# A change to a kernel

A Trainium2 kernel in Tile for eight cores. Each change is traced through the code before it is run; then its result is given, and at the end why.

## The inputs

From the reference program:

~~~python
D_MODEL = 1024
BATCH = 1
SEQ = 512
DEPTH = 2
GRID_W = 64
CTX_LEN = 256
N_BRANCH = 3
BRANCH_W = D_MODEL // 2
CONV_K = 31
DN_HEADS = 4
DN_HEAD_K = BRANCH_W // DN_HEADS
DN_HEAD_V = BRANCH_W // DN_HEADS
DN_CHUNK = 64
SHORT_K = 3
DA_HEADS = 4
DA_HEAD = BRANCH_W // (2 * DA_HEADS)
ROPE_BASE = 10000.0
Q_BLOCK = 128
RMS_EPS = 1e-6
LN_EPS = 1e-5
IN_WIDTHS = (BRANCH_W, BRANCH_W, BRANCH_W,
             BRANCH_W, BRANCH_W, BRANCH_W, BRANCH_W,
             2 * DN_HEADS, 2 * DN_HEADS,
             BRANCH_W, BRANCH_W, BRANCH_W, BRANCH_W,
             N_BRANCH * D_MODEL)
IN_SPLITS = tuple(sum(IN_WIDTHS[:i + 1]) for i in range(len(IN_WIDTHS) - 1))
N_IN = sum(IN_WIDTHS)
kernel_name = 'hybrid_conv_deltanet_diffattn_prefix_dit'
_drawn_inputs = setup_float32
def setup_float32(seed: int = 0) -> dict:
    key = jax.random.key(0)
    ks = jax.random.split(key, 24)
    f32 = jnp.float32
    nrm = lambda k, shape, s: jax.random.normal(k, shape, f32) * s
    dt = jnp.exp(jax.random.uniform(ks[11], (DEPTH, 2, DN_HEADS), f32, math.log(0.001), math.log(0.1)))
    return {
        'x': nrm(ks[0], (BATCH, SEQ, D_MODEL), 1.0),
        'c': nrm(ks[1], (BATCH, D_MODEL), 1.0),
        'ctx': nrm(ks[2], (BATCH, CTX_LEN, D_MODEL), 1.0),
        'c_ctx': nrm(ks[3], (D_MODEL,), 1.0),
        'w_ada': nrm(ks[4], (DEPTH, D_MODEL, 3 * D_MODEL), 0.5 * D_MODEL ** -0.5),
        'b_ada': nrm(ks[5], (DEPTH, 3 * D_MODEL), 0.01),
        'norm_g': 1.0 + nrm(ks[6], (DEPTH, D_MODEL), 0.02),
        'w_in': nrm(ks[7], (DEPTH, D_MODEL, N_IN), D_MODEL ** -0.5),
        'conv_w': nrm(ks[8], (DEPTH, CONV_K, BRANCH_W), CONV_K ** -0.5),
        'conv_b': nrm(ks[9], (DEPTH, BRANCH_W), 0.01),
        'conv_ln_g': 1.0 + nrm(ks[10], (DEPTH, BRANCH_W), 0.02),
        'conv_ln_b': nrm(ks[12], (DEPTH, BRANCH_W), 0.01),
        'dn_conv_w': nrm(ks[13], (DEPTH, SHORT_K, 3 * BRANCH_W), SHORT_K ** -0.5),
        'dn_a_log': jnp.log(jax.random.uniform(ks[14], (DEPTH, 2, DN_HEADS), f32, 1.0, 16.0)),
        'dn_dt_bias': dt + jnp.log(-jnp.expm1(-dt)),
        'dn_norm_g': 1.0 + nrm(ks[15], (DEPTH, DN_HEAD_V), 0.02),
        'da_q_norm_g': 1.0 + nrm(ks[16], (DEPTH, DA_HEAD), 0.02),
        'da_k_norm_g': 1.0 + nrm(ks[17], (DEPTH, DA_HEAD), 0.02),
        'da_lambda': nrm(ks[18], (DEPTH, 4, DA_HEAD), 0.1),
        'da_subln_g': 1.0 + nrm(ks[19], (DEPTH, 2 * DA_HEAD), 0.02),
        'w_branch': nrm(ks[20], (DEPTH, N_BRANCH, BRANCH_W, D_MODEL), BRANCH_W ** -0.5),
        'w_out': nrm(ks[21], (DEPTH, D_MODEL, D_MODEL), D_MODEL ** -0.5),
    }
def setup_float32(seed=0):
    import zlib
    import numpy as np
    out = dict(_drawn_inputs(seed))
    spreads = {}
    factors = {'b_ada': 5.97,
     'norm_g': 8.0,
     'conv_b': 8.0,
     'conv_ln_g': 8.0,
     'conv_ln_b': 8.0,
     'dn_norm_g': 8.0,
     'da_q_norm_g': 8.0,
     'da_k_norm_g': 8.0,
     'da_lambda': 4.456,
     'da_subln_g': 8.0}
    for name, (base, spread) in spreads.items():
        noise = np.random.default_rng([zlib.crc32(name.encode()), seed]).standard_normal(out[name].shape)
        drawn = base * np.exp(spread * noise) if base else spread * noise
        out[name] = jnp.asarray(drawn.astype(out[name].dtype))
    for name, factor in factors.items():
        out[name] = (out[name] * factor).astype(out[name].dtype)
    return out
def setup_inputs():
    return {k: jnp.asarray(v).astype(jnp.bfloat16) for k, v in setup_float32(0).items()}
~~~

## The kernel

This version passes the check below. Parts that the changes do not touch are left out, as marked.

~~~python
import math
import ml_dtypes
import numpy as np
import concourse.bass as bass
import concourse.tile as tile
from concourse import mybir
AF = mybir.ActivationFunctionType
ALU = mybir.AluOpType
F32 = mybir.dt.float32
BF = mybir.dt.bfloat16
H = mybir.dt.float16
I32 = mybir.dt.int32
LN2 = math.log(2.0)
P = 128
GROUP = [list(range(8))]
EPS = 1e-6
LN_EPS = 1e-5
BIG = -1.0e9
GS = ((0, 2, 256), (2, 4, 512))
PADOFF = (0, 258)
# ... lines 21 to 28 left out
def _host_consts():
# ... lines 30 to 49 left out
    for lv in range(7):
# ... lines 51 to 61 left out
    cb = np.concatenate([eye] + masks + [rt, eye64, ind2], axis=1).astype(bf)
# ... lines 63 to 69 left out
def kernel(tc, ins, outs):
# ... lines 71 to 74 left out
    cb_d = nc.inline_tensor(cb_np, name="cbst")
    cs_d = nc.inline_tensor(cs_np, name="rope")
    pid = nc.partition_id()
    sdir = pid % 2
    head = pid // 2
    import contextlib
    st = contextlib.ExitStack()
    with st:
        cp = st.enter_context(tc.sbuf_pool(name="const", bufs=1))
        wp = st.enter_context(tc.sbuf_pool(name="weights", bufs=1))
        ap = st.enter_context(tc.sbuf_pool(name="acts", bufs=1))
        sp = st.enter_context(tc.sbuf_pool(name="small", bufs=2))
        pp = st.enter_context(tc.psum_pool(name="ps", bufs=4))
        def psum(name):
            return pp.tile([P, 512], F32, name=name, tag="ps")
        def psumb(name):
            return pp.tile([P, 512], F32, name=name, tag="po", bufs=2)
        def psumc(name):
            return pp.tile([P, 512], F32, name=name, tag="pc", bufs=2)
        def psum_bf(name, dt=BF):
            return pp.tile([P, 1024], dt, name=name, tag="ps")
        V, A, G = nc.vector, nc.scalar, nc.gpsimd
        xin = ap.tile([96, 1024], BF, name="xin", tag="e1")
# ... lines 98 to 142 stand in the diff
        pr1 = cp.tile([22, P], BF, name="pr1")
        nc.sync.dma_start(
            out=pr1[0:18, :],
            in_=ins["dn_conv_w"].rearrange("l t (b x) -> (l t b) x", b=3)[:, bass.ds(head * 128, 128)],
        )
        alog = cp.tile([P, 2, 16], BF, name="alog")
# ... lines 149 to 151 left out
        pr2 = cp.tile([100, 64], BF, name="pr2")
        nc.sync.dma_start(out=pr2[0:62, :], in_=ins["conv_w"].rearrange("l k c -> (l k) c")[:, bass.ds(pid * 64, 64)])
        nc.sync.dma_start(out=pr2[62:64, :], in_=ins["da_q_norm_g"][:, :])
        nc.sync.dma_start(out=pr2[64:66, :], in_=ins["da_k_norm_g"][:, :])
        nc.sync.dma_start(out=pr2[66:68, :], in_=ins["conv_b"][:, bass.ds(pid * 64, 64)])
        nc.sync.dma_start(out=pr2[68:84, :], in_=ins["conv_ln_g"].rearrange("l (r p) -> (l r) p", p=64))
# ... lines 158 to 170 stand in the diff
            for n, nm in ((0, "wbc"), (2, "wba"), (1, "wbd")):
                t = wp.tile([P, 4, 1024], BF, name=f"{nm}{l}", tag=nm)
                dmas.append(nc.sync.dma_start(out=t[:], in_=ins["w_branch"][l, n].rearrange("(k p) n -> p k n", p=P)))
                d[nm] = t
            t = wp.tile([P, 8, 1024], BF, name=f"wo{l}", tag="wo")
# ... lines 176 to 189 stand in the diff
        identf = cp.tile([P, P], F32, name="identf")
        V.tensor_copy(identf[:], ident)
        onesf = cp.tile([P, P], F32, name="onesf")
        G.memset(onesf[:], 1.0)
        ones = cp.tile([P, P], BF, name="ones")
        G.memset(ones[:], 1.0)
# ... lines 196 to 199 left out
        def rsq(dst, src, scale, eps, name):
            p, w = src.shape[0], src.shape[1]
            xv = sp.tile([p, w], F32, name=f"rx{name}", bufs=1)
            iv = sp.tile([p, w], I32, name=f"ri{name}", bufs=1)
            V.tensor_scalar(xv[:], src, scale, eps, ALU.mult, ALU.add)
            V.tensor_scalar(iv[:], xv[:].bitcast(I32), 1, None, ALU.logical_shift_right)
            V.tensor_scalar(dst.bitcast(I32), iv[:], -1, 0x5F3759DF, ALU.mult, ALU.add)
            t = iv[:].bitcast(F32)
            for _ in range(2):
                V.tensor_tensor(t, dst, dst, ALU.mult)
                V.scalar_tensor_tensor(t, t, -0.5, xv[:], ALU.mult, ALU.mult)
                V.scalar_tensor_tensor(dst, t, 1.5, dst, ALU.add, ALU.mult)
# ... lines 212 to 261 left out
        xres = cp.tile([96, 1024], F32, name="xres")
        G.tensor_copy(xres[:], xin[:])
        ss = cp.tile([96, 4], F32, name="ss")
        for half in range(2):
            junk = sp.tile([96, 512], BF, name="junk", bufs=1)
            A.activation(junk[:], xin[:, half * 512 : half * 512 + 512], AF.Square, accum_out=ss[:, half : half + 1])
        def params():
            ps1 = psum_bf("ps_p1")
            nc.tensor.transpose(ps1[:, 0:22], pr1[:], ident[0:22, 0:22])
            nc.tensor.transpose(ps1[0:64, 32:132], pr2[:], ident[0:100, 0:100])
            V.tensor_copy(dnw[:].rearrange("p a -> p a"), ps1[:, 0:18])
            V.tensor_scalar(ogf[:, 0, :], ps1[:, 18:20], 0.5, None, ALU.mult)
            for l in range(2):
# ... lines 275 to 281 stand in the diff
                V.tensor_copy(cw[64 * ei : 64 * ei + 64, :, eo, p0 : p0 + n_], cwv[:, :, k0 : k0 + 2 * n_ - 1 : 2])
            for l in range(2):
                V.tensor_copy(dtb[:, l : l + 1], alog[:, 1, bass.ds(sdir * 4 + head + 8 * l, 1)])
# ... lines 285 to 290 stand in the diff
            V.tensor_tensor(lamp[:], lt[:, :, 0, :], lt[:, :, 1, :], ALU.mult)
            V.tensor_reduce(lams[:], lamp[:], mybir.AxisListType.X, ALU.add)
            A.activation(lams[:], lams[:], AF.Exp)
            for l in range(2):
                V.tensor_tensor(neglam[:, l : l + 1], lams[:, 2 * l + 1 : 2 * l + 2], lams[:, 2 * l : 2 * l + 1], ALU.subtract)
                V.tensor_scalar(neglam[:, l : l + 1], neglam[:, l : l + 1], -lam_init[l], None, ALU.add)
        lam_init = [0.8 - 0.6 * math.exp(-0.3 * l) for l in range(2)]
# ... lines 298 to 304 stand in the diff
        dtb = cp.tile([P, 2], F32, name="dtb")
        nega = cp.tile([P, 2], F32, name="nega")
        neglam = cp.tile([P, 2], F32, name="neglam")
        ident16 = cp.tile([P, P], H, name="ident16")
        rotf = cp.tile([P, P], F32, name="rotf")
        trif = cp.tile([P, P], F32, name="trif")
        def build_diag(l):
            dgs = cp.tile([P, 9, P], BF, name=f"dgs{l}", tag="dgs")
            dgc = cp.tile([P, 16, 128], BF, name=f"dgc{l}", tag="dgc")
# ... lines 314 to 327 left out
        pads = []
        for nm in ("k", "q", "v"):
# ... lines 330 to 332 left out
        CW0, CW1 = 15, 15 + 256 + 30
        cpad = cp.tile([P, 256 + 512 + 64], H, name="cpad")
        G.memset(cpad[:], 0.0)
        Wb = W
        for l in range(2):
            last = l == 1
            Wl = Wb[l]
            xg = [1] if last else [0, 1]
            tk = 64 if last else 96
            t0 = 32 if last else 0
            def tv(g):
                return slice(64, 96) if g == 0 else slice(0, 64)
            ada, hA = ADA[l]
            V.tensor_tensor(ss[:, 2:3], ss[:, 0:1], ss[:, 1:2], ALU.add)
            rx = sp.tile([96, 1], F32, name="rx")
            rsq(rx[:], ss[:, 2:3], 1.0 / 1024, EPS, "x")
# ... lines 349 to 351 left out
            with tc.collective(replica_groups=GROUP, shared_outs=[t[:] for tt in hT for t in tt], sems=4) as cc:
# ... lines 353 to 359 stand in the diff
                        nc.tensor.transpose(ps_h[:, kk * 96 : kk * 96 + 96], xn[:, kk * 128 : kk * 128 + 128], identf[0:96, 0:96])
                    phv = ps_h[:, 0:384].rearrange("p (k t) -> p k t", k=4)
                    for g in (1, 0):
                        v = 1 - g
                        hm = sp.tile([P, 4, TN[g]], F32, name=f"hm{g}", bufs=1)
# ... lines 365 to 373 left out
            if l == 0:
                V.tensor_copy(ident16[:], ident)
                V.tensor_copy(rotf[:], rotm)
                V.tensor_copy(trif[:], tri)
# ... lines 378 to 386 stand in the diff
                    first_mm = nc.tensor.matmul(
                        ps[0 : m1 - m0, 0:n], w[:, k, m0:m1], hmov(g, k), start=k == 0, stop=k == 7
                    )
                    mm_log.append(first_mm)
                return ps
# ... lines 392 to 435 stand in the diff
            sqq = ap.tile([P, 768], BF, name="sqq", tag="sqq")
            qlo = 256 if last else 0
            V.tensor_tensor(sqq[:, qlo:768], qT[:, qlo:768], qT[:, qlo:768], ALU.mult)
            for c in range(6):
                nc.tensor.matmul(
                    ps_s[:, 16 + 2 * c : 18 + 2 * c], bd[64:66, c * 128 : (c + 1) * 128], identf[64:66, 64:66], start=True, stop=True
# ... lines 442 to 474 left out
            gr = sp.tile([P, 3, 6], F32, name="gr")
# ... lines 476 to 488 left out
            V.scalar_tensor_tensor(colb[:], lr[:, 0:6], -0.5, cum[:, 0, :], ALU.mult, ALU.subtract)
            ex = sp.tile([P, 4, 6], F32, name="ex")
            V.tensor_tensor(ex[:, 0, :], gr[:, 2, :], cum[:, 0, :], ALU.add)
            V.tensor_tensor(ex[:, 1, :], colb[:], cum[:, 1, :], ALU.add)
            V.tensor_scalar(ex[:, 2, :], spl[:, 0, :], -1.0, -math.log(2.0), ALU.mult, ALU.add)
# ... lines 494 to 501 stand in the diff
            VK = ap.tile([P, 6, 256], H, name="VK", tag="xr")
            Kd = ap.tile([P, 6, P], H, name="Kd")
            def rows(g, r, name, mask=None):
                c0, nch, n = GS[g]
                ps = psum(name)
# ... lines 507 to 516 left out
            for g in (0, 1):
# ... lines 518 to 552 left out
                ps_kt = psum_bf("ps_kt", H)
                ps_vt = psum_bf("ps_vt", H)
                for ci in range(nch):
                    cs_ = slice((c0 + ci) * 128, (c0 + ci + 1) * 128)
                    nc.tensor.transpose(ps_kt[:, ci * 128 : (ci + 1) * 128], kT[:, cs_], ident16[:])
                    nc.tensor.transpose(ps_vt[:, ci * 128 : (ci + 1) * 128], vT[:, cs_], ident16[:])
                def scale(o, ps, r):
                    V.tensor_tensor(
                        o,
                        ps[:, 0:n].rearrange("p (c i) -> p c i", c=nch),
# ... lines 563 to 606 stand in the diff
            Qg = ap.tile([P, 6, P], H, name="Qg", tag="sqq")
            def pos(c):
                return sdir * (1 - 2 * c) + c if c < 2 else sdir * (7 - 2 * c) + c
            for c2 in range(3):
# ... lines 611 to 619 stand in the diff
                ps_b = psum("ps_b")
                for ci in range(nch):
                    c = c0 + ci
                    nc.tensor.matmul(ps_mm[:, ci * 128 : (ci + 1) * 128], UW[:, c, 128:256], Kd[:, c], start=True, stop=True)
                    nc.tensor.matmul(ps_b[:, ci * 128 : (ci + 1) * 128], Kd[:, c], UW[:, c, 0:128], start=True, stop=True)
# ... lines 625 to 633 left out
            for g in xg:
                c0, nch, n = GS[g]
                ps_q = psum("ps_q")
                for ci in range(nch):
                    c = c0 + ci
                    nc.tensor.matmul(ps_q[:, ci * 128 : (ci + 1) * 128], UW[:, c, 128:256], PT[:, c], start=True, stop=True)
                V.tensor_tensor(
                    Qg[:, c0 : c0 + nch].rearrange("p c i -> p (c i)"), qe[:, c0 * 128 : c0 * 128 + n], ps_q[:, 0:n], ALU.subtract
# ... lines 642 to 659 stand in the diff
                c0, nch, n = GS[g]
                ps_o = psum("ps_o")
                for ci in range(nch):
                    c = c0 + ci
                    o = ps_o[:, ci * 128 : (ci + 1) * 128]
# ... lines 665 to 706 stand in the diff
            av = ap.tile([P, 6, P], H, name="av")
            ps_as = psumb("ps_as")
            sqa = ap.tile([P, 768], BF, name="sqa")
            qkraw = ap.tile([P, 768], F32, name="qkraw")
# ... lines 711 to 717 stand in the diff
                    nc.tensor.matmul(ps_as[:, 2 * c : 2 * c + 2], sqa[:, c * 128 : (c + 1) * 128], ind2, start=True, stop=True)
            ra = sp.tile([P, 12], F32, name="ra")
            rsq(ra[:], ps_as[:, 0:12], 1.0 / 64, EPS, "a")
            rah = sp.tile([P, 12], BF, name="rah")
# ... lines 722 to 755 left out
                        nc.tensor.matmul(ps_v[:, ci * 128 : (ci + 1) * 128], lh, Wl["av"][:, k, :], start=k == 0, stop=k == 7)
                A.copy(av[:, c0 : c0 + nch], ps_v[:, 0:n].rearrange("p (c i) -> p c i", c=nch))
            oas = ap.tile([P, 8, tk], H, name=f"oas{l}", tag="dqT")
            oar = ap.tile([P, 8, tk], H, name=f"oar{l}", tag="oar")
            for g in xg:
# ... lines 761 to 770 left out
                nm = sp.tile([P, 4], BF, name="nm")
# ... lines 772 to 788 left out
                for kt in range(nk):
                    nc.tensor.matmul(ps_av[:, 0:n], av[:, kt], pT[:, kt, :], start=kt == 0, stop=kt == nk - 1)
                ps_su = psumb("ps_su")
                for ci in range(nch):
                    for kt in range(nk):
# ... lines 794 to 810 stand in the diff
                    oas[:, :, tv(g)],
# ... lines 812 to 817 stand in the diff
                        inc = cc.remote_dma_broadcast_einops(o[:], s_[:], remote_sem=cc.sems[i], rearrange=pat)
                        cc.wait_inc(cc.sems[i], inc, acquire=[o[:]])
            m = ap.tile([P, 8, tk], F32, name=f"m{l}", tag="qkraw")
            mb = ap.tile([P, 8, tk], H, name=f"mb{l}", tag="mb")
            grv = gr[:].rearrange("p r j t -> p (r j) t")
            def branch(n, y, w, alloc, first, final):
                for half in range(2):
                    ps = alloc("ps_br")
# ... lines 826 to 838 left out
                    if not first:
                        V.tensor_tensor(mb[:, half * 4 : half * 4 + 4] if final else mh, mh, pm[:], ALU.add)
            def headnorm(o, zog, name, alloc):
                sq = ap.tile([P, 4, tk], BF, name=f"sqh{name}{l}", tag="sqh")
                V.tensor_tensor(sq[:], o[:], o[:], ALU.mult)
                ps = alloc("ps_hn")
# ... lines 845 to 856 stand in the diff
                return y
            a2a(
                (
                    (czr, czs, "R p S a t -> S p R a t"),
                    (zr, zs, "R p S t -> S p R t"),
# ... lines 862 to 882 left out
            cy = ap.tile([64, 8, tk], F32, name=f"cy{l}", tag="bd")
# ... lines 884 to 889 left out
            yc = ap.tile([P, 4, tk], H, name=f"yc{l}", tag="yc")
            for e in range(2):
                V.scalar_tensor_tensor(
                    yc[64 * e : 64 * e + 64], cy[:].rearrange("p (h s) t -> p h s t", s=2)[:, :, e, :], 0.25,
# ... lines 894 to 908 stand in the diff
            V.scalar_tensor_tensor(oa[:], oav[:, :, 1, :], neglam[:, l : l + 1], oav[:, :, 0, :], ALU.mult, ALU.add)
# ... lines 910 to 940 left out
~~~

## The check

Each version is built for the chip and then run in the instruction-level simulator with its race detector on. The run must end, and the outputs must be finite and agree with the reference within bounds. A version can fail by a data race, a semaphore race, a deadlock, NaN or inf, wrong values, a read of memory that it has not written, or a refusal by the build. The simulator fills memory that was never written with NaN and refuses most reads of bytes that still belong to an earlier tile. Tile gives a tile its slot at its first write; tiles of one tag take their slots in the order in which the code first writes them, while other ready work may be reordered; a deadlock over slots is found when the kernel is built. The race detector takes semaphore waits and drains, with what follows from them, as order. Queue order serves between TensorE's matmuls and transposes, except in the row-tile case below; on another engine it does not order a compute instruction's write after an earlier compute instruction's read, whatever the distance. It also counts as data races, when nothing orders them, two engines on one PSUM bank and 32-partition quadrant, reads included; two matmuls from different row tiles of one tiling mode into one bank and quadrant; and two Pool instructions in which different Q7 cores both read or both write the same 16 partitions, the cores being counted from each operand's start partition. A wait on an engine's compute instruction covers its earlier compute instructions. Most reads of SBUF or PSUM bytes last written under another tensor's name are refused, padding included.

## Change 1, to the kernel above

~~~diff
--- before.py
+++ after.py
@@ -98,45 +98,54 @@
         vr = cp.tile([38, P], BF, name="vr")
         cb = cp.tile([P, cb_np.shape[1]], BF, name="cb")
         wada0 = ap.tile([P, 8, 384], BF, name="wada0", tag="pT1")
+        nc.scalar.dma_start(out=cb[:, 0:128], in_=cb_d[:, 0:128])
         nc.sync.dma_start(out=vr[0:8, :], in_=ins["c"][0].rearrange("(k p) -> k p", p=P))
-        nc.scalar.dma_start(out=cb[:, 0:128], in_=cb_d[:, 0:128])
-        nc.sync.dma_start(out=vr[8:16, :], in_=ins["c_ctx"].rearrange("(k p) -> k p", p=P))
+        nc.scalar.dma_start(out=vr[8:16, :], in_=ins["c_ctx"].rearrange("(k p) -> k p", p=P))
+        nc.sync.dma_start(out=vr[16:32, :], in_=ins["norm_g"].rearrange("l (k p) -> (l k) p", p=P))
+        nc.scalar.dma_start(out=vr[32:38, :], in_=ins["b_ada"].rearrange("l (j p) -> (l j) p", p=P))
+        nc.sync.dma_start(out=wada0[:], in_=ins["w_ada"][0].rearrange("(k p) n -> p k n", p=P))
         nc.scalar.dma_start(out=xin[0:64, :], in_=ins["x"][0])
-        nc.sync.dma_start(out=xin[64:96, :], in_=ins["ctx"][0])
-        nc.scalar.dma_start(out=vr[16:32, :], in_=ins["norm_g"].rearrange("l (k p) -> (l k) p", p=P))
-        nc.sync.dma_start(out=wada0[:], in_=ins["w_ada"][0].rearrange("(k p) n -> p k n", p=P))
-        nc.scalar.dma_start(out=vr[32:38, :], in_=ins["b_ada"].rearrange("l (j p) -> (l j) p", p=P))
+        nc.scalar.dma_start(out=xin[64:96, :], in_=ins["ctx"][0])
         ident = cb[:, 0:128]
         negmask = [cb[:, 128 * (1 + l) : 128 * (2 + l)] for l in range(7)]
         rotm = cb[:, 1024:1152]
         eye64 = cb[:, 1152:1216]
         ind2 = cb[:, 1216:1218]
-        W = []
         w_in = ins["w_in"]
-        def load_win(l):
-            d = {}
-            def sl(name, ncols, parts):
+        def gated(dmas, after):
+            for i in dmas:
+                tc.add_manual_dep(
+                    i.ins, after.ins.name,
+                    mybir.DependencyInfo(mybir.DependencyClass.Sync, mybir.DependencyReason.DATA), reason="load later",
+                )
+        def load_win(l, names, d):
+            parts = {
+                "dk": [(head * 128 + 2048, 128)],
+                "cz": [(pid * 64 + 1024, 64), (sdir * 4 + head + 3584, 1), (sdir * 4 + head + 3592, 1)],
+                "dq": [(head * 128 + 1536, 128)],
+                "dv": [(head * 128 + 2560, 128)],
+                "qk": [(pid * 64 + 3600, 64), (pid * 64 + 4112, 64)],
+                "av": [(head * 128 + 4624, 128)],
+                "vg": [(pid * 64, 64), (pid * 64 + 512, 64)],
+                "z": [(head * 128 + sdir * 2064 + 3072, 128)],
+                "ga": [(pid * 384 + 5648, 384)],
+            }
+            dmas = []
+            for name in names:
+                ncols = sum(n for _, n in parts[name])
                 t = wp.tile([P, 8, ncols], BF, name=f"w{name}{l}", tag=f"w{name}")
                 o = 0
-                for off, n in parts:
-                    nc.sync.dma_start(
+                for off, n in parts[name]:
+                    dmas.append(nc.sync.dma_start(
                         out=t[:, :, o : o + n],
                         in_=w_in[l, :, bass.ds(off, n)].rearrange("(k p) n -> p k n", p=P),
                         allow_slow_non_contiguous=n < 4,
-                    )
+                    ))
                     o += n
                 d[name] = t
-            sl("dk", 128, [(head * 128 + 2048, 128)])
-            sl("cz", 66, [(pid * 64 + 1024, 64), (sdir * 4 + head + 3584, 1), (sdir * 4 + head + 3592, 1)])
-            sl("dq", 128, [(head * 128 + 1536, 128)])
-            sl("dv", 128, [(head * 128 + 2560, 128)])
-            sl("qk", 128, [(pid * 64 + 3600, 64), (pid * 64 + 4112, 64)])
-            sl("av", 128, [(head * 128 + 4624, 128)])
-            sl("vg", 128, [(pid * 64, 64), (pid * 64 + 512, 64)])
-            sl("z", 128, [(head * 128 + sdir * 2064 + 3072, 128)])
-            sl("ga", 384, [(pid * 384 + 5648, 384)])
-            return d
-        W.append(load_win(0))
+            return dmas
+        W = [{}, {}]
+        load_win(0, ["dk"], W[0])
         dirc = cp.tile([P, 384], BF, name="dircs")
         nc.sync.dma_start(out=dirc[:], in_=dirc_d[bass.ds(sdir * 128, 128), :])
         tri, capP, capA = dirc[:, 0:128], dirc[:, 128:256], dirc[:, 256:384]
@@ -158,13 +167,18 @@
         nc.sync.dma_start(out=pr2[84:100, :], in_=ins["conv_ln_b"].rearrange("l (r p) -> (l r) p", p=64))
         nc.sync.dma_start(out=pr1[18:20, :], in_=ins["dn_norm_g"][:, :])
         nc.sync.dma_start(out=pr1[20:22, :], in_=ins["da_subln_g"][:, :])
+        load_win(0, ["dq"], W[0])
         rope = cp.tile([P, 1024], F32, name="ropec")
-        nc.sync.dma_start(out=rope[:], in_=cs_d[:, :])
-        lamt = ap.tile([P, 2, 4, 64], BF, name="lamt", tag="sqk")
-        nc.sync.dma_start(out=lamt[:], in_=ins["da_lambda"][:, :, :].flatten().partition_broadcast(P).rearrange("p (l a c) -> p l a c", l=2, a=4))
+        lamt = ap.tile([P, 2, 4, 64], BF, name="lamt", tag="oar")
         wada1 = [ap.tile([P, 4, 384], BF, name=f"wada1{i}", tag=("UW", "czr")[i]) for i in range(2)]
-        for i in range(2):
-            nc.sync.dma_start(out=wada1[i][:], in_=ins["w_ada"][1, 512 * i : 512 * i + 512].rearrange("(k p) n -> p k n", p=P))
+        def load_rest():
+            ds_ = [nc.sync.dma_start(out=lamt[:], in_=ins["da_lambda"][:, :, :].flatten().partition_broadcast(P).rearrange("p (l a c) -> p l a c", l=2, a=4))]
+            ds_ += load_win(0, ["cz", "dv", "qk"], W[0])
+            ds_.append(nc.sync.dma_start(out=rope[:], in_=cs_d[:, :]))
+            ds_ += load_win(0, ["av", "vg", "z", "ga"], W[0])
+            for i in range(2):
+                ds_.append(nc.sync.dma_start(out=wada1[i][:], in_=ins["w_ada"][1, 512 * i : 512 * i + 512].rearrange("(k p) n -> p k n", p=P)))
+            return ds_
         def load_merge(l, after=None):
             d = {}
             dmas = []
@@ -176,14 +190,8 @@
             dmas.append(nc.sync.dma_start(out=t[:], in_=ins["w_out"][l].rearrange("(k p) n -> p k n", p=P)))
             d["wo"] = t
             if after is not None:
-                for i in dmas:
-                    tc.add_manual_dep(
-                        i.ins, after.ins.name,
-                        mybir.DependencyInfo(mybir.DependencyClass.Sync, mybir.DependencyReason.DATA), reason="load later",
-                    )
+                gated(dmas, after)
             return d
-        W[0].update(load_merge(0))
-        W.append(load_win(1))
         warm = cp.tile([1, 1], F32, name="warm")
         V.memset(warm[:], 0.0)
         A.activation(warm[:], warm[:], AF.Exp)
@@ -275,7 +283,8 @@
                 V.tensor_scalar(ogf[:, 1, l : l + 1], ps1[:, 20 + l : 21 + l], 0.5 * (1.0 - lam_init[l]), None, ALU.mult)
             V.tensor_scalar(qkgf[0:64, :], ps1[0:64, 94:96], 0.125, None, ALU.mult)
             V.tensor_copy(qkgf[64:128, :], ps1[0:64, 96:98])
-            V.tensor_copy(cvbf[:], ps1[0:64, 98:100])
+            V.tensor_copy(cvbf[0:64, :], ps1[0:64, 98:100])
+            V.tensor_copy(cvbf[64:128, :], ps1[0:64, 98:100])
             V.tensor_copy(lng[:].rearrange("p a l r -> p (a l r)"), ps1[0:64, 100:132])
             cwv = ps1[0:64, 32:94].rearrange("p (l k) -> p l k", l=2)
             for ei, eo, k0, n_, p0 in ((0, 0, 0, 16, 0), (1, 0, 1, 15, 0), (0, 1, 1, 15, 1), (1, 1, 0, 16, 0)):
@@ -285,6 +294,7 @@
                 V.tensor_copy(nega[:, l : l + 1], alog[:, 0, bass.ds(sdir * 4 + head + 8 * l, 1)])
             A.activation(nega[:], nega[:], AF.Exp)
             V.tensor_scalar(nega[:], nega[:], -1.0, None, ALU.mult)
+        def lambdas():
             lamp = ap.tile([P, 4, 64], F32, name="lamp", tag="rb")
             lams = cp.tile([P, 4], F32, name="lams")
             lt = lamt[:].rearrange("p l (a b) c -> p (l a) b c", b=2)
@@ -298,7 +308,7 @@
         dnw = cp.tile([P, 18], BF, name="dnw")
         ogf = cp.tile([P, 2, 2], F32, name="ogf")
         qkgf = cp.tile([P, 2], F32, name="qkgf")
-        cvbf = cp.tile([64, 2], F32, name="cvbf")
+        cvbf = cp.tile([P, 2], F32, name="cvbf")
         lng = cp.tile([64, 2, 2, 8], BF, name="lng")
         cw = cp.tile([P, 2, 2, 16], BF, name="cw")
         G.memset(cw[:], 0.0)
@@ -353,7 +363,10 @@
                 for i in range(2):
                     xsl = slice(512 * i, 512 * i + 512)
                     xn = ap.tile([96, 512], F32, name=f"xn{i}", tag=("t1", "t2")[i])
-                    V.tensor_scalar(xn[:], (xin if l == 0 else xres)[:, xsl], rx[:], None, ALU.mult)
+                    if i == 0:
+                        V.tensor_scalar(xn[:], (xin if l == 0 else xres)[:, xsl], rx[:], None, ALU.mult)
+                    else:
+                        A.activation(xn[:], (xin if l == 0 else xres)[:, xsl], AF.Copy, scale=rx[:])
                     ps_h = psum("ps_h")
                     for kk in range(4):
                         k = 4 * i + kk
@@ -378,9 +391,15 @@
                 params()
             dgs, dgc = build_diag(l)
             mm_log = []
+            gate_mm = [None]
             def hmov(g, k):
                 return hT[k // 4][g][:, k % 4].rearrange("p r t -> p (r t)")
             def proj(w, m0, m1, g, name, alloc=psum):
+                if gate_mm[0] is not None:
+                    with tc.issue_after(gate_mm[0].ins):
+                        return proj_(w, m0, m1, g, name, alloc)
+                return proj_(w, m0, m1, g, name, alloc)
+            def proj_(w, m0, m1, g, name, alloc):
                 ps = alloc(name)
                 n = GS[g][2]
                 for k in range(8):
@@ -392,44 +411,68 @@
             qkvT = {}
             cz_ps = {}
             bd = ap.tile([P, 768], F32, name="bd")
-            def dproj(nm, idx, groups):
-                o = ap.tile([P, 768], H, name=f"d{nm}T")
-                for g in groups:
-                    c0, nch, n = GS[g]
-                    ps = proj(Wl["d" + nm], 0, 128, g, f"ps_d{nm}")
-                    pad = pads[idx]
-                    A.copy(pad[:, PADOFF[g] + 1 : PADOFF[g] + 1 + n], ps[:, 0:n])
-                    ps2 = psum(f"ps_c{nm}")
-                    for t in range(3):
-                        nc.tensor.matmul(
-                            ps2[:, 0:n], dgs[:, {"q": 0, "k": 1, "v": 2}[nm] + 3 * t, :],
-                            pad[:, PADOFF[g] + t : PADOFF[g] + t + n], start=t == 0, stop=t == 2,
+            units = []
+            for nm, idx, groups in (("k", 0, (1, 0)), ("q", 1, (1,) if last else (1, 0)), ("cz", 3, (1, 0)), ("v", 2, (1, 0))):
+                units += [(nm, idx, g) for g in groups]
+            def dproj(nm, idx, g):
+                if nm == "cz":
+                    return proj(Wl["cz"], 0, 66, g, "ps_cz")
+                return proj(Wl["d" + nm], 0, 128, g, f"ps_d{nm}")
+            def dconv(nm, idx, g, ps):
+                c0, nch, n = GS[g]
+                if nm == "cz":
+                    A.copy(bd[64:66, c0 * 128 : c0 * 128 + n], ps[64:66, 0:n])
+                    if g in xg:
+                        th = sp.tile([P, 512], H, name="th")
+                        A.activation(th[0:64, 0:n], ps[0:64, 0:n], AF.Tanh, scale=0.5)
+                        V.scalar_tensor_tensor(
+                            czs[:, :, 1, tv(g)],
+                            th[0:64, 0:n].rearrange("p (r t) -> p r t", r=8), 1.0,
+                            ps[0:64, 0:n].rearrange("p (r t) -> p r t", r=8), ALU.add, ALU.mult,
                         )
-                    th = sp.tile([P, 512], H, name="th")
-                    A.activation(th[:, 0:n], ps2[:, 0:n], AF.Tanh, scale=0.5)
-                    V.scalar_tensor_tensor(o[:, c0 * 128 : c0 * 128 + n], th[:, 0:n], 1.0, ps2[:, 0:n], ALU.add, ALU.mult)
-                qkvT[nm] = o
-            dproj("k", 0, [0, 1])
-            dproj("q", 1, xg)
+                    return
+                if nm not in qkvT:
+                    qkvT[nm] = ap.tile([P, 768], H, name=f"d{nm}T")
+                o = qkvT[nm]
+                pad = pads[idx]
+                (A.copy if nm != "q" else V.tensor_copy)(pad[:, PADOFF[g] + 1 : PADOFF[g] + 1 + n], ps[:, 0:n])
+                ps2 = psum(f"ps_c{nm}")
+                for t in range(3):
+                    nc.tensor.matmul(
+                        ps2[:, 0:n], dgs[:, {"q": 0, "k": 1, "v": 2}[nm] + 3 * t, :],
+                        pad[:, PADOFF[g] + t : PADOFF[g] + t + n], start=t == 0, stop=t == 2,
+                    )
+                th = sp.tile([P, 512], H, name="th")
+                A.activation(th[:, 0:n], ps2[:, 0:n], AF.Tanh, scale=0.5)
+                V.scalar_tensor_tensor(o[:, c0 * 128 : c0 * 128 + n], th[:, 0:n], 1.0, ps2[:, 0:n], ALU.add, ALU.mult)
             czs = ap.tile([64, 8, 2, tk], H, name=f"czs{l}", tag="czs")
             czr = ap.tile([64, 8, 2, tk], H, name=f"czr{l}", tag="czr")
-            for g in (0, 1):
-                c0, nch, n = GS[g]
-                ps = proj(Wl["cz"], 0, 66, g, "ps_cz")
-                A.copy(bd[64:66, c0 * 128 : c0 * 128 + n], ps[64:66, 0:n])
-                if g in xg:
-                    th = sp.tile([P, 512], H, name="th")
-                    A.activation(th[0:64, 0:n], ps[0:64, 0:n], AF.Tanh, scale=0.5)
-                    V.scalar_tensor_tensor(
-                        czs[:, :, 1, tv(g)],
-                        th[0:64, 0:n].rearrange("p (r t) -> p r t", r=8), 1.0,
-                        ps[0:64, 0:n].rearrange("p (r t) -> p r t", r=8), ALU.add, ALU.mult,
-                    )
+            pend = []
+            for u in units:
+                if u[0] == "v" and u[2] == 1:
+                    break
+                pend.append((u, dproj(*u)))
+                if l == 0 and u[0] == "k" and u[2] == 1:
+                    gated(load_rest(), mm_log[7])
+                    W[0].update(load_merge(0, after=mm_log[7]))
+                if len(pend) > 2:
+                    u_, ps_ = pend.pop(0)
+                    dconv(*u_, ps_)
+            pv = [dproj("v", 2, 1)]
+            for u_, ps_ in pend:
+                dconv(*u_, ps_)
+            pv.append(dproj("v", 2, 0))
+            for g in (1, 0):
+                dconv("v", 2, g, pv[1 - g])
+            vT = qkvT["v"]
+            gate_mm[0] = mm_log[-1]
+            if l == 0:
+                load_win(1, ["dk", "dq", "cz", "dv", "qk", "av", "vg", "z", "ga"], W[1])
             kT, qT = qkvT["k"], qkvT["q"]
             if l == 0:
                 ADA.append(adaln(1, lambda k, j: wada1[k // 4][:, k % 4, j * 128 : (j + 1) * 128]))
             else:
-                Wl.update(load_merge(1, after=mm_log[-1]))
+                Wl.update(load_merge(1, after=mm_log[7]))
             ps_s = psum("ps_s")
             sqk = ap.tile([P, 768], BF, name="sqk", tag="sqk")
             V.tensor_tensor(sqk[:], kT[:], kT[:], ALU.mult)
@@ -494,8 +537,6 @@
             V.tensor_copy(ex[:, 3, :], cum[:, 1, :])
             exs = sp.tile([P, 4, 6], F32, name="exs")
             A.activation(exs[:], ex[:], AF.Exp)
-            dproj("v", 2, [0, 1])
-            vT = qkvT["v"]
             UT = ap.tile([P, 6, P], H, name="UT")
             PT = ap.tile([P, 6, P], H, name="PT")
             qe = ap.tile([P, 768], H, name="qe", tag="qe")
@@ -563,44 +604,44 @@
                         exs[:, r, c0 : c0 + nch].unsqueeze(2).to_broadcast([P, nch, P]),
                         ALU.mult,
                     )
-                scale(VK[:, c0 : c0 + nch, 0:128], ps_vt, 2)
                 scale(VK[:, c0 : c0 + nch, 128:256], ps_kt, 0)
-                scale(Kd[:, c0 : c0 + nch], ps_kt, 1)
-            Tc = [None, None]
-            Nc = [None, None]
+                for ci in range(nch):
+                    c = c0 + ci
+                    A.activation(VK[:, c, 0:128], ps_vt[:, ci * 128 : (ci + 1) * 128], AF.Copy, scale=exs[:, 2, c : c + 1])
+                    A.activation(Kd[:, c], ps_kt[:, ci * 128 : (ci + 1) * 128], AF.Copy, scale=exs[:, 1, c : c + 1])
+            NT = [None] * 3
             for lv in range(7):
-                for g in (0, 1):
-                    c0, nch, n = GS[g]
-                    mk = negmask[lv].unsqueeze(1).to_broadcast([P, nch, P])
+                for g in (1, 2, 0):
+                    mk = negmask[lv].unsqueeze(1).to_broadcast([P, 2, P])
                     ps_z = psum("ps_z")
-                    for ci in range(nch):
+                    for ci in range(2):
                         nc.tensor.matmul(
-                            ps_z[:, ci * 128 : (ci + 1) * 128], UT[:, c0 + ci], ident16[:] if lv == 0 else Tc[g][:, ci],
+                            ps_z[:, ci * 128 : (ci + 1) * 128], UT[:, 2 * g + ci], ident16[:] if lv == 0 else NT[g][:, 1, ci],
                             start=True, stop=True,
                         )
-                    pz = ps_z[:, 0:n].rearrange("p (c i) -> p c i", c=nch)
+                    pz = ps_z[:, 0:256].rearrange("p (c i) -> p c i", c=2)
                     if lv == 0:
-                        newT = sp.tile([P, nch, P], H, name=f"T{g}")
-                        V.tensor_tensor(newT[:], pz, mk, ALU.mult)
-                        newN = sp.tile([P, nch, P], H, name=f"N{g}")
-                        V.tensor_tensor(newN[:], UT[:, c0 : c0 + nch], mk, ALU.mult)
-                        Tc[g], Nc[g] = newT, newN
+                        new = sp.tile([P, 2, 2, P], H, name=f"NT{g}")
+                        V.tensor_tensor(new[:, 1], pz, mk, ALU.mult)
+                        V.tensor_tensor(new[:, 0], UT[:, 2 * g : 2 * g + 2], mk, ALU.mult)
+                        NT[g] = new
                         continue
-                    Z = ap.tile([P, nch, P], H, name=f"Z{g}")
+                    Z = sp.tile([P, 2, P], H, name=f"Z{g}", bufs=1)
                     V.tensor_tensor(Z[:], pz, mk, ALU.mult)
                     ps_n = psum("ps_n")
-                    for ci in range(nch):
-                        nc.tensor.matmul(ps_n[:, ci * 128 : (ci + 1) * 128], Z[:, ci], Nc[g][:, ci], start=True, stop=True)
-                    newN = sp.tile([P, nch, P], H, name=f"N{g}")
-                    A.copy(newN[:], ps_n[:, 0:n].rearrange("p (c i) -> p c i", c=nch))
-                    if lv < 6:
-                        ps_t = psum("ps_t")
-                        for ci in range(nch):
-                            nc.tensor.matmul(ps_t[:, ci * 128 : (ci + 1) * 128], Nc[g][:, ci], Z[:, ci], start=True, stop=True)
-                        newT = sp.tile([P, nch, P], H, name=f"T{g}")
-                        (A.copy if g == 1 else V.tensor_copy)(newT[:], ps_t[:, 0:n].rearrange("p (c i) -> p c i", c=nch))
-                        Tc[g] = newT
-                    Nc[g] = newN
+                    nt = 2 if lv < 6 else 1
+                    for ci in range(2):
+                        nc.tensor.matmul(ps_n[:, ci * 128 : (ci + 1) * 128], Z[:, ci], NT[g][:, 0, ci], start=True, stop=True)
+                    if nt == 2:
+                        for ci in range(2):
+                            nc.tensor.matmul(
+                                ps_n[:, 256 + ci * 128 : 256 + (ci + 1) * 128], NT[g][:, 0, ci], Z[:, ci], start=True, stop=True
+                            )
+                    new = sp.tile([P, 2, 2, P], H, name=f"NT{g}")
+                    (V.tensor_copy if (g == 0 and lv % 2) else A.copy)(
+                        new[:, 0:nt].rearrange("p a c i -> p (a c i)"), ps_n[:, 0 : 256 * nt]
+                    )
+                    NT[g] = new
             UW = ap.tile([P, 6, 256], H, name="UW", tag="UW")
             Mpos = ap.tile([P, 6, P], H, name="Mpos", tag="dkT")
             Bpos = ap.tile([P, 6, P], F32, name="Bpos", tag="e1")
@@ -611,9 +652,9 @@
                 ps_u = psum("ps_u")
                 for e in range(2):
                     c = 2 * c2 + e
-                    N_ = Nc[0][:, c] if c < 2 else Nc[1][:, c - 2]
+                    N_ = NT[c2][:, 0, e]
                     nc.tensor.matmul(ps_u[:, e * 256 : (e + 1) * 256], N_, VK[:, c], start=True, stop=True)
-                (A.copy if c2 % 2 else V.tensor_copy)(UW[:, 2 * c2 : 2 * c2 + 2], ps_u[:].rearrange("p (c i) -> p c i", c=2))
+                (A.copy if c2 != 1 else V.tensor_copy)(UW[:, 2 * c2 : 2 * c2 + 2], ps_u[:].rearrange("p (c i) -> p c i", c=2))
             for g in (0, 1):
                 c0, nch, n = GS[g]
                 ps_mm = psum("ps_mm")
@@ -642,18 +683,16 @@
                 )
             Spos = ap.tile([P, 6, P], H, name="Spos", tag="sqk")
             Snat = ap.tile([P, 6, P], H, name="Snat", tag="dvT")
-            V.memset(Snat[:], 0.0)
+            G.memset(Snat[:], 0.0)
             def chunkof(p):
                 return pos(p)
             V.tensor_copy(Spos[:, 1], Bpos[:, 0])
-            V.tensor_copy(Snat[:, bass.ds(chunkof(1), 1), :].rearrange("p a i -> p (a i)"), Bpos[:, 0])
+            A.copy(Snat[:, bass.ds(chunkof(1), 1), :].rearrange("p a i -> p (a i)"), Bpos[:, 0])
             for p_ in range(1, 5):
                 ps_st = psum("ps_st")
                 nc.tensor.matmul(ps_st[:, 0:128], Mpos[:, p_], Spos[:, p_], start=True, stop=True)
                 V.tensor_tensor(Spos[:, p_ + 1], ps_st[:, 0:128], Bpos[:, p_], ALU.add)
-                V.tensor_tensor(
-                    Snat[:, bass.ds(chunkof(p_ + 1), 1), :].rearrange("p a i -> p (a i)"), ps_st[:, 0:128], Bpos[:, p_], ALU.add
-                )
+                A.copy(Snat[:, bass.ds(chunkof(p_ + 1), 1), :].rearrange("p a i -> p (a i)"), Spos[:, p_ + 1])
             ods = ap.tile([P, 8, tk], H, name=f"ods{l}", tag="qe")
             odr = ap.tile([P, 8, tk], H, name=f"odr{l}", tag="odr")
             for g in xg:
@@ -665,42 +704,6 @@
                     nc.tensor.matmul(o, UW[:, c, 0:128], PT[:, c], start=True, stop=False)
                     nc.tensor.matmul(o, Snat[:, c], Qg[:, c], start=False, stop=True)
                 A.copy(ods[:, :, tv(g)], ps_o[:, 0:n].rearrange("p (r t) -> p r t", r=8))
-            for g in xg:
-                c0, nch, n = GS[g]
-                ps = proj(Wl["vg"], 0, 128, g, "ps_vg", psumc)
-                th = sp.tile([P, 512], H, name="thc")
-                A.activation(th[0:64, 0:n], ps[64:128, 0:n], AF.Tanh, scale=0.5)
-                off = CW0 if g == 0 else CW1
-                V.scalar_tensor_tensor(cpad[0:64, off : off + n], th[0:64, 0:n], 1.0, ps[0:64, 0:n], ALU.add, ALU.mult)
-                V.tensor_copy(cpad[64:128, off - 1 : off - 1 + n], cpad[0:64, off : off + n])
-                ps_cv = psumc("ps_cv")
-                for t in range(16):
-                    s0 = off - 15 + 2 * t
-                    nc.tensor.matmul(ps_cv[:, 0 : n // 2], dgc[:, t, :], cpad[:, s0 : s0 + n : 2], start=t == 0, stop=t == 15)
-                for e in range(2):
-                    V.tensor_scalar(
-                        czs[:, :, 0, tv(g)][:, :, e::2], ps_cv[64 * e : 64 * e + 64, 0 : n // 2].rearrange("p (r t) -> p r t", r=8),
-                        cvbf[:, l : l + 1], None, ALU.add,
-                    )
-            zs = ap.tile([P, 8, tk], H, name=f"zs{l}", tag="zs")
-            zr = ap.tile([P, 8, tk], H, name=f"zr{l}", tag="zr")
-            gs = ap.tile([P, 8, 3, tk], H, name=f"gs{l}", tag="gs")
-            gr = ap.tile([P, 8, 3, tk], H, name=f"gr{l}", tag="gr")
-            for g in xg:
-                c0, nch, n = GS[g]
-                ps = proj(Wl["z"], 0, 128, g, "ps_z_", psumc)
-                th = sp.tile([P, 512], H, name="thc")
-                A.activation(th[:, 0:n], ps[:, 0:n], AF.Tanh, scale=0.5)
-                V.scalar_tensor_tensor(
-                    zs[:, :, tv(g)],
-                    th[:, 0:n].rearrange("p (r t) -> p r t", r=8), 1.0,
-                    ps[:, 0:n].rearrange("p (r t) -> p r t", r=8), ALU.add, ALU.mult,
-                )
-                for j in range(3):
-                    ps = proj(Wl["ga"], 128 * j, 128 * j + 128, g, "ps_ga", psumc)
-                    A.activation(
-                        gs[:, :, j, tv(g)], ps[:, 0:n].rearrange("p (r t) -> p r t", r=8), AF.Tanh, scale=0.5
-                    )
             aq = ap.tile([65, 768], H, name="aq")
             ak = ap.tile([65, 768], H, name="ak")
             G.memset(ak[64:65, :], 64.0)
@@ -711,7 +714,7 @@
             for g in (0, 1):
                 c0, nch, n = GS[g]
                 ps = proj(Wl["qk"], 0, 128, g, "ps_qk", psumb)
-                V.tensor_copy(qkraw[:, c0 * 128 : c0 * 128 + n], ps[:, 0:n])
+                A.copy(qkraw[:, c0 * 128 : c0 * 128 + n], ps[:, 0:n])
                 A.activation(sqa[:, c0 * 128 : c0 * 128 + n], ps[:, 0:n], AF.Square)
                 for ci in range(nch):
                     c = c0 + ci
@@ -794,17 +797,13 @@
                         nc.tensor.matmul(
                             ps_su[:, ci : ci + 1], pT[:, kt, ci * 128 : (ci + 1) * 128], ones[:, 0:1], start=kt == 0, stop=kt == nk - 1
                         )
-                rs = sp.tile([P, 4], F32, name="rs")
-                V.reciprocal(rs[:, 0:nch], ps_su[:, 0:nch])
-                rsh = sp.tile([P, 4], BF, name="rsh")
-                V.tensor_copy(rsh[:, 0:nch], rs[:, 0:nch])
-                rsl = sp.tile([P, 4], BF, name="rsl")
-                V.tensor_tensor(rsl[:, 0:nch], rs[:, 0:nch], rsh[:, 0:nch], ALU.subtract)
+                rs = sp.tile([P, 4], H, name="rs")
+                with nc.allow_low_precision("normalizer rounded like its product"):
+                    V.reciprocal(rs[:, 0:nch], ps_su[:, 0:nch])
                 ps_rb = psumb("ps_rb")
                 for ci in range(nch):
                     o = ps_rb[:, ci * 128 : (ci + 1) * 128]
-                    nc.tensor.matmul(o, rsh[:, ci : ci + 1].to_broadcast([P, P]), ident, start=True, stop=False)
-                    nc.tensor.matmul(o, rsl[:, ci : ci + 1].to_broadcast([P, P]), ident, start=False, stop=True)
+                    nc.tensor.matmul(o, rs[:, ci : ci + 1].to_broadcast([P, P]), ident16[:], start=True, stop=True)
                 rb = ap.tile([P, 512], F32, name="rb", tag="rb")
                 A.copy(rb[:, 0:n], ps_rb[:, 0:n])
                 V.tensor_tensor(
@@ -812,6 +811,42 @@
                     ps_av[:, 0:n].rearrange("p (r t) -> p r t", r=8),
                     rb[:, 0:n].rearrange("p (r t) -> p r t", r=8), ALU.mult,
                 )
+            for g in xg:
+                c0, nch, n = GS[g]
+                ps = proj(Wl["vg"], 0, 128, g, "ps_vg", psumc)
+                th = sp.tile([P, 512], H, name="thc")
+                A.activation(th[0:64, 0:n], ps[64:128, 0:n], AF.Tanh, scale=0.5)
+                off = CW0 if g == 0 else CW1
+                V.scalar_tensor_tensor(cpad[0:64, off : off + n], th[0:64, 0:n], 1.0, ps[0:64, 0:n], ALU.add, ALU.mult)
+                G.tensor_copy(cpad[64:128, off - 1 : off - 1 + n], cpad[0:64, off : off + n])
+                ps_cv = psumc("ps_cv")
+                for t in range(16):
+                    s0 = off - 15 + 2 * t
+                    nc.tensor.matmul(ps_cv[:, 0 : n // 2], dgc[:, t, :], cpad[:, s0 : s0 + n : 2], start=t == 0, stop=t == 15)
+                for e in range(2):
+                    A.activation(
+                        czs[:, :, 0, tv(g)][:, :, e::2], ps_cv[64 * e : 64 * e + 64, 0 : n // 2].rearrange("p (r t) -> p r t", r=8),
+                        AF.Identity, bias=cvbf[64 * e : 64 * e + 64, l : l + 1],
+                    )
+            zs = ap.tile([P, 8, tk], H, name=f"zs{l}", tag="zs")
+            zr = ap.tile([P, 8, tk], H, name=f"zr{l}", tag="zr")
+            gs = ap.tile([P, 8, 3, tk], H, name=f"gs{l}", tag="gs")
+            gr = ap.tile([P, 8, 3, tk], H, name=f"gr{l}", tag="gr")
+            for g in xg:
+                c0, nch, n = GS[g]
+                ps = proj(Wl["z"], 0, 128, g, "ps_z_", psumc)
+                th = sp.tile([P, 512], H, name="thc")
+                A.activation(th[:, 0:n], ps[:, 0:n], AF.Tanh, scale=0.5)
+                V.scalar_tensor_tensor(
+                    zs[:, :, tv(g)],
+                    th[:, 0:n].rearrange("p (r t) -> p r t", r=8), 1.0,
+                    ps[:, 0:n].rearrange("p (r t) -> p r t", r=8), ALU.add, ALU.mult,
+                )
+                for j in range(3):
+                    ps = proj(Wl["ga"], 128 * j, 128 * j + 128, g, "ps_ga", psumc)
+                    A.activation(
+                        gs[:, :, j, tv(g)], ps[:, 0:n].rearrange("p (r t) -> p r t", r=8), AF.Tanh, scale=0.5
+                    )
             def a2a(pairs):
                 with tc.collective(replica_groups=GROUP, shared_outs=[o[:] for o, _, _ in pairs], sems=len(pairs)) as cc:
                     for i, (o, s_, pat) in enumerate(pairs):
@@ -845,12 +880,14 @@
                 for h in range(4):
                     nc.tensor.matmul(ps[0:tk, h : h + 1], sq[:, h, :], ones_h[:, 0:1], start=True, stop=True)
                 V.tensor_tensor(o[:], o[:], zog[:], ALU.mult)
-                r_ = sp.tile([tk, 4], F32, name=f"rh{tk}")
-                rsq(r_[:], ps[0:tk, 0:4], 1.0, EPS, f"h{tk}")
+                rf = sp.tile([tk, 4], F32, name=f"rf{tk}")
+                rsq(rf[:], ps[0:tk, 0:4], 1.0, EPS, f"h{tk}")
+                r_ = sp.tile([tk, 4], H, name=f"rh{tk}")
+                V.tensor_copy(r_[:], rf[:])
                 ps2 = alloc("ps_hr")
                 for h in range(4):
                     nc.tensor.matmul(
-                        ps2[:, h * tk : (h + 1) * tk], r_[:, h : h + 1].to_broadcast([tk, P]), identf[0:tk, 0:tk], start=True, stop=True
+                        ps2[:, h * tk : (h + 1) * tk], r_[:, h : h + 1].to_broadcast([tk, P]), ident16[0:tk, 0:tk], start=True, stop=True
                     )
                 y = ap.tile([P, 4, tk], H, name=f"{name}{l}", tag=name)
                 V.tensor_tensor(y[:], o[:], ps2[:, 0 : 4 * tk].rearrange("p (h t) -> p h t", h=4), ALU.mult)
@@ -894,15 +931,17 @@
                     czr[:].rearrange("p (h s) a t -> p h s a t", s=2)[:, :, e, 1, :], ALU.mult, ALU.mult,
                 )
             branch(0, yc, "wbc", psumc, True, False)
-            gl = ap.tile([P, 8, 96], F32, name=f"gl{l}", tag="bd")
+            gl = ap.tile([P, 8, 96], H, name=f"gl{l}", tag="bd")
             G.tensor_scalar(gl[:, :, 0:64], ada[:, 0, 16:24].unsqueeze(2).to_broadcast([P, 8, 64]), 0.5, None, ALU.mult)
             G.tensor_scalar(gl[:, :, 64:96], ada[:, 1, 16:24].unsqueeze(2).to_broadcast([P, 8, 32]), 0.5, None, ALU.mult)
             gatT = ap.tile([96, 1024], F32, name=f"gatT{l}", tag="gatT")
             for half in range(2):
                 ps = psumc("ps_gt")
                 for d4 in range(4):
-                    nc.tensor.matmul(ps[0:96, d4 * 128 : d4 * 128 + 128], gl[:, half * 4 + d4, :], identf[:], start=True, stop=True)
+                    nc.tensor.matmul(ps[0:96, d4 * 128 : d4 * 128 + 128], gl[:, half * 4 + d4, :], ident16[:], start=True, stop=True)
                 A.copy(gatT[:, half * 512 : half * 512 + 512], ps[0:96, :])
+            if l == 0:
+                lambdas()
             a2a(((oar, oas, "R p S t -> S p R t"),))
             oav = oar[:].rearrange("p (h s) t -> p h s t", s=2)
             oa = ap.tile([P, 4, tk], F32, name=f"oa{l}", tag="dA")
~~~

### Trace

1. Hunks in order.
- Start DMAs move between the sync and scalar queues (`vr`, `xin`). `load_win` becomes a by-name loader returning its DMAs, and only `dk` loads at once.
- `dq` loads later. `rope`, `lamt` (tag `sqk` to `oar`), `wada1` and the other weights go into `load_rest`. `load_merge(0)` and `load_win(1)` leave the start.
- `params`: `cvbf` becomes [P, 2]; `lambdas()` is split off.
- `xn1` moves to ScalarE.
- `proj` is wrapped in `issue_after`; the q, k, v, cz projections are pipelined over `units`.
- The old `dproj("v")` is removed. `VK`/`Kd` scaling moves partly to ScalarE. The inversion uses three chunk pairs and a joint `NT` tile.
- `UW` indexing follows. `Snat` goes to Pool memset and ScalarE copies.
- The vg, z and ga blocks move behind attention; `cpad` shift goes to Pool; conv bias goes to ScalarE.
- `rs`, `r_` and `gl` become fp16 against `ident16`. `lambdas()` runs before the `oar` exchange.

2. Start loads. `vr` rows 0:8, 8:16, 16:32 and 32:38 are each written once, summing to 38. `xin[0:64]` and `[64:96]` cover 96. All are traced ahead of their readers, so the queue exchange leaves no byte unwritten.

3. Does every weight exist before use? `W = [{}, {}]`, and `Wl = Wb[l]` is the same dict, updated in place. Layer 0: `dk` and `dq` load early. After unit k,1, `gated(load_rest(), mm_log[7])` traces `cz, dv, qk, av, vg, z, ga`. The first of these read is `cz` at unit five. `load_win(1, ...)` runs in layer 0 after v, with all nine names. Merge weights come from `load_merge(0, ...)` and, in layer 1, `load_merge(1, after=mm_log[7])`. `mm_log` holds eight entries after the first projection, so index 7 exists.

4. Can the gate close a cycle? `mm_log[7]` needs `wdk0` and `hT`. `hT` needs `xin`, `vr`, `wada0`, `cb`, none of them gated. `params()` reads `pr1`, `pr2` and `alog`, all loaded earlier; its former reader of `lamt` is now in `lambdas`. `rope` serves the attention, traced later. No gated transfer feeds the gating matmul.

5. Layer-1 weights share one slot per tag with layer 0. `wga1` waits for the last `ga` matmul of layer 0, which needs only `wga0`, `hT` and a `pc` bank. No DMA traced behind it feeds those. The wait ends.

6. PSUM slots of tag `ps` (4). Units in layer 0: k1, k0, q1, q0, cz1, cz0, then v. After q1 three are live; `dconv(k1)` takes the fourth for `ps2`. `A.copy` frees k1 and the activation with the STT frees `ps2`, both traced before or independent of q0. At q0: k0, q1, `ps2`, q0, four at most. At the loop's end cz1 and cz0 pend; v1 makes three; the cz units take no `ps2`; v0 follows. `dconv("v", 2, g, pv[1 - g])` gives g=1 `pv[0]`, which is v1. Layer 1 lacks q0 and ends with cz1 and cz0 pending too. No first write needs a release that only a later one enables.

7. `issue_after`. `gate_mm[0] = mm_log[-1]` is set after the last v projection and recreated as `[None]` each layer. Later projections gain an edge to an earlier matmul, which points backwards in trace order.

8. Does `lamt` in tag `oar` collide? Its first write is in `load_rest`. The tile `oar` is called before `lambdas()` but first written in the exchange, which is traced after `lambdas()`. So the slot passes lamt, oar0, oar1. `lamp` in tag `rb` follows both layer-0 `rb` tiles, already read. `neglam` is written before `oa` reads it. `wada1` in `UW` and `czr`: `adaln(1, ...)` reads both before `UW` or `czr` is first written.

9. Inversion. Pairs g=0,1,2 cover chunks 0-1, 2-3, 4-5. lv 0: `new[:, 1]` gets the transpose, `new[:, 0]` gets N. lv 3: z = UT.T @ T, masked; then N' = Z.T @ N in columns 0:256 and T' = N.T @ Z in 256:512, copied as 512. These equal the removed formulas. lv 6: `nt` is 1, only `new[:, 0]` is written, and `N_ = NT[c2][:, 0, e]` reads only that half. Each matmul is a single start, so clearing bits in the bank loses no sum. Bytes: old T/N 2·(512+1024)·2 = 6144; new 3·1024·2 = 6144. Z is 1536 either way.

10. `VK` and `Kd`. `exs[:, 2, c : c + 1]` is [P, 1] fp32, a legal activation scale, and fp16 reads of PSUM are legal for ScalarE. V still reads `ps_kt` while ScalarE does too; same-bank pairs of two engines are serialised by the framework.

11. `Snat`. The Pool memset covers six chunks; the ScalarE copies then overwrite five in dynamic positions. The source is `Spos[:, p_ + 1]`, fp16, just written by V from the same sum, so values match the removed direct write. The matmul reads follow in trace.

12. Pool copy of `cpad`. `G.tensor_copy(cpad[64:128, ...], cpad[0:64, ...])` makes core 0 write partitions 64-79, where the whole-tile `G.memset(cpad[:], 0.0)` used core 4. Is that pair ordered? The V write to `cpad[0:64]` needs the memset, and the copy needs that V write, so a real wait chain stands between them. The two groups' copies use equal cores. The later `gl` writes, full height, sit in tag `bd` behind `cy`, which is filled from `czr`, hence from `czs`, the convolution and this copy: ordered. Among the other Pool writes are `G.memset(ak[64:65, :], 64.0)` and `G.memset(Snat[:], 0.0)`. They touch different tensors, but core 0 and core 4 both write partition 64's group. The Trainium skill demands a wait when one core reads what a different one wrote, which is absent here; whether the detector flags disjoint bytes, and whether the framework waits, stays an open risk.

13. Conv bias. Input `ps_cv[64e:64e+64]` pairs with bias `cvbf[64e:64e+64]`, both halves now written from `ps1[0:64, 98:100]`. Output is `czs[:, :, 0, ...]` in SBUF; plane 1 came from the cz unit. Together they fill `czs` before its exchange.

14. fp16 range. `rs` is the inverse of a softmax sum; the lines defining `nm` and the exponent are left out. If `nm` is the row maximum, the sum lies roughly between 0.4 and 2000, so `rs` is above 5e-4 and far below 65504. `r_` is at most 1/sqrt(1e-6) = 1000. `gl` is an order-one gate. Relative rounding 2^-11 is near that of the fp16 outputs. `ident16` is written in layer 0 before all three uses, both operands of each matmul are fp16, and the reciprocal stands under `allow_low_precision`.

15. Moved vg, z and ga blocks: `zs`, `gs` and `czs` are still written before `a2a`, and `psumc` keeps two banks with each tile drained by its own readers. `dgc` is held longer, but layer 1's rebuild merely waits.

16. Weighing. No certain fault was met. The riskiest access is the Pool `cpad` shift with differing start partitions, ordered after the memset by the V write `cpad[0:64, off : off + n]`. Behind it come Pool neighbours on disjoint tensors and the fp16 `rs`, whose range rests on left-out lines. The forecast is a pass.

Verdict before the run: it passes the check (chance of passing: 77 in 100).

### Result

The version passed the check.

## Why change 1 passed

A near version deadlocked:

~~~text
concourse.bass_interp.DeadlockException: Deadlock detected!
Tile sqk_557 (needed by I-558, InstTensorTensor from kernel.py::478) is waiting for a slot of tag 'sqk' (without tag= or offset=, a tile's tag is its name) of pool 'acts' (bufs=1); all of that tag's slots are held by lamt_150.
Tile Snat_1057 (needed by I-1058, InstMemset from kernel.py::686) is waiting for a slot of tag 'dvT' of pool 'acts' (bufs=1); all of that tag's slots are held by dvT_479.
Tile oas0_1236 (needed by I-1273, InstTensorTensor from kernel.py::809) is waiting for a slot of tag 'dqT' of pool 'acts' (bufs=1); all of that tag's slots are held by dqT_427.
[cut]
~~~

From that version to this one:

~~~diff
--- before.py
+++ after.py
@@ -170,5 +170,5 @@
         load_win(0, ["dq"], W[0])
         rope = cp.tile([P, 1024], F32, name="ropec")
-        lamt = ap.tile([P, 2, 4, 64], BF, name="lamt", tag="sqk")
+        lamt = ap.tile([P, 2, 4, 64], BF, name="lamt", tag="oar")
         wada1 = [ap.tile([P, 4, 384], BF, name=f"wada1{i}", tag=("UW", "czr")[i]) for i in range(2)]
         def load_rest():
~~~

The easiest break was the slot that `lamt` borrows. Its DMA in `load_rest` writes it early, but `lambdas()`, its only reader, now runs late, after the attention and just before the `oar` exchange. The check's text says that a tile takes its slot at its first write, in code order within a tag. It then holds the slot until everything that accesses it is done.

With `tag="sqk"`, the message shows `sqk_557` waiting on `lamt_150`. The code supplies the rest. `lambdas()` writes `lamp` with `tag="rb"`, first written after layer 0's attention tiles `rb = ap.tile([P, 512], F32, name="rb", tag="rb")`. Each `rb` is freed only by the multiply into `oas`. The message has `oas0_1236` waiting on `dqT_427`. The readers of `dqT` still outstanding are likely those behind the norms that start from `sqk`; some of those lines are left out. So `sqk` waits on `lamt`, `lamt` on `lamp`, `lamp` on `rb`, `rb` on `oas`, `oas` on `dqT`, and `dqT` likely on `sqk`. `Snat_1057` waiting on `dvT_479` is likely another result of the same stall.

`tag="oar"` breaks the cycle. The `oar` tile is first written in the exchange `a2a(((oar, oas, "R p S t -> S p R t"),))`, traced after `lambdas()`, so nothing that `lambdas()` needs waits on that slot.

On a chip. No chip run of this version is shown, and a pass in the simulator leaves that open.

The trace in hindsight. Step 8 decided it: the slot passes from lamt to oar0 to oar1, and `lamp` follows layer 0's `rb` tiles. It did not show why the old tag would close a cycle, and step 16 ranked the `cpad` copy as riskiest instead.

Step 5 is false in "which needs only `wga0`, `hT` and a `pc` bank": `proj` also puts the `ga` matmuls behind `gate_mm[0]`, the last v projection. That edge points backwards, so the wait still ends.

Step 11 names `Spos[:, p_ + 1]` as the source of the `Snat` copies. That holds for four of the five: the first copy reads `Bpos[:, 0]`, as the removed line did, so its value does not change either.

The pass shows that the checker reports no race over the Pool writes to `ak` and `Snat`, step 12's doubt. By the check's text such a pair counts as a data race when nothing orders it, so here the two are ordered. It also shows that the outputs stayed finite and within bounds with the fp16 values on these inputs. Step 14's range for `rs` rested on left-out lines, and its size for `gl` was a guess; step 12's link from `czr` to `cy` also rested on left-out lines.

To carry over. When a reader of a preloaded tile is moved later, check every tile of its tag that is first written before that reader, and whether the reader's own output tile waits, through its tag, on work behind them.
